# A change to a kernel

A Trainium2 kernel in raw Bass. Each change is traced through the code before it is run; then its result is given, and at the end why.

## The inputs

From the reference program:

~~~python
D_MODEL = 1024
BATCH = 1
SEQ = 1024
DEPTH = 1
GRID_W = 64
CTX_LEN = 256
CHUNK = 128
GMLP_HEADS = 4
GMLP_W = D_MODEL // 2
GMLP_DH = GMLP_W // GMLP_HEADS
MLSTM_HEADS = 4
MLSTM_W = D_MODEL // 2
MLSTM_DH = MLSTM_W // MLSTM_HEADS
D_MIX = GMLP_W + MLSTM_W
CONV_W = 3
N_EXPERTS = 16
EC_FACTOR = 2
D_EXPERT = 2 * D_MODEL
EPS = 1e-6
U_COL = 0
VG_COL = GMLP_W
Q_COL = 2 * GMLP_W
O_COL = Q_COL + MLSTM_W
K_COL = O_COL + MLSTM_W
PROJ_W = K_COL + 2 * MLSTM_W + 4 * MLSTM_HEADS
kernel_name = 'hybrid_gmlp_mlstm_expert_choice_dit_block'
_drawn_inputs = setup_inputs
def setup_inputs(seed: int = 0) -> dict:
    key = jax.random.key(seed)
    ks = jax.random.split(key, 22)
    nrm = lambda k, shape, s: jax.random.normal(k, shape, jnp.float32) * s
    f_bias = jnp.linspace(3.0, 6.0, MLSTM_HEADS, dtype=jnp.float32)
    return {
        'x': nrm(ks[0], (BATCH, SEQ, D_MODEL), 1.0),
        'c': nrm(ks[1], (BATCH, D_MODEL), 1.0),
        'ctx': nrm(ks[2], (BATCH, CTX_LEN, D_MODEL), 1.0),
        'c_ctx': nrm(ks[3], (D_MODEL,), 1.0),
        'w_mod': nrm(ks[4], (DEPTH, D_MODEL, 6 * D_MODEL), 0.5 * D_MODEL ** -0.5),
        'b_mod': nrm(ks[5], (DEPTH, 6 * D_MODEL), 0.02),
        'norm_mix_g': 1.0 + nrm(ks[6], (DEPTH, D_MODEL), 0.02),
        'w_in': nrm(ks[7], (DEPTH, D_MODEL, PROJ_W), D_MODEL ** -0.5),
        'conv_q': nrm(ks[8], (DEPTH, CONV_W, MLSTM_W), CONV_W ** -0.5),
        'conv_k': nrm(ks[9], (DEPTH, CONV_W, MLSTM_W), CONV_W ** -0.5),
        'b_igate': nrm(ks[10], (DEPTH, 2, MLSTM_HEADS), 0.1),
        'b_fgate': f_bias + nrm(ks[11], (DEPTH, 2, MLSTM_HEADS), 0.1),
        'gmlp_ws': nrm(ks[12], (DEPTH, GMLP_HEADS, CHUNK, CHUNK), CHUNK ** -0.5),
        'gmlp_bs': 1.0 + nrm(ks[13], (DEPTH, GMLP_HEADS, CHUNK), 0.02),
        'mlstm_norm_g': 1.0 + nrm(ks[14], (DEPTH, MLSTM_W), 0.02),
        'w_out': nrm(ks[15], (DEPTH, D_MIX, D_MODEL), D_MIX ** -0.5),
        'norm_ffn_g': 1.0 + nrm(ks[16], (DEPTH, D_MODEL), 0.02),
        'w_router': nrm(ks[17], (DEPTH, D_MODEL, N_EXPERTS), D_MODEL ** -0.5),
        'w_gate_e': nrm(ks[18], (DEPTH, N_EXPERTS, D_MODEL, D_EXPERT), D_MODEL ** -0.5),
        'w_up_e': nrm(ks[19], (DEPTH, N_EXPERTS, D_MODEL, D_EXPERT), D_MODEL ** -0.5),
        'w_down_e': nrm(ks[20], (DEPTH, N_EXPERTS, D_EXPERT, D_MODEL), D_EXPERT ** -0.5),
        'final_g': 1.0 + nrm(ks[21], (D_MODEL,), 0.02),
    }
def setup_inputs(seed=0):
    import zlib
    import numpy as np
    out = dict(_drawn_inputs(seed))
    spreads = {}
    factors = {'ctx': 16.374,
     'norm_mix_g': 7.75,
     'b_igate': 64.0,
     'gmlp_bs': 8.0,
     'mlstm_norm_g': 8.0,
     'norm_ffn_g': 8.0,
     'final_g': 7.372}
    for name, (base, spread) in spreads.items():
        noise = np.random.default_rng([zlib.crc32(name.encode()), seed]).standard_normal(out[name].shape)
        drawn = base * np.exp(spread * noise) if base else spread * noise
        out[name] = jnp.asarray(drawn.astype(out[name].dtype))
    for name, factor in factors.items():
        out[name] = (out[name] * factor).astype(out[name].dtype)
    return out
~~~

## The kernel

This version passes the check below. Parts that the changes do not touch are left out, as marked.

~~~python
import math
from contextlib import ExitStack
import concourse.bass as bass
from concourse import mybir
ALU = mybir.AluOpType
ACT = mybir.ActivationFunctionType
AX = mybir.AxisListType
F32 = mybir.dt.float32
F32R = mybir.dt.float32r
BF16 = mybir.dt.bfloat16
U32 = mybir.dt.uint32
P = 128
EPS = 1e-6
MASKED = -1e30
def hybrid_block(nc, x, c, ctx, c_ctx, w_mod, b_mod, norm_mix_g, w_in, conv_q, conv_k, b_igate, b_fgate,
                 gmlp_ws, gmlp_bs, mlstm_norm_g, w_out, norm_ffn_g, w_router, w_gate_e, w_up_e,
                 w_down_e, final_g, out, ffn_in, stream, modrows):
    D = x.shape[2]
    T = x.shape[1]
    TC = ctx.shape[1]
    KT = D // P
    NT = T // P
    NTC = TC // P
    NE = w_router.shape[2]
    CAP = 2 * T // NE
    H = gmlp_ws.shape[1]
    W = H * P
# ... lines 28 to 33 left out
    assert CAP == P and W == 512 and D == 1024 and H == 4
# ... lines 35 to 39 left out
    Q0, O0, K0 = 2 * W, 3 * W, 4 * W
    V0, G0 = K0 + W, K0 + 2 * W
    MODC = 6 * D // W
    MOD_A = 2 * D // W
    MOD_B = MODC - MOD_A
    MSLOT = 2
    MOD_ORDER = [0, 2, 1, 3]
    PIECES = [(("mod", i), n % 2) for n, i in enumerate(MOD_ORDER)]
# ... lines 48 to 54 stand in the diff
    ESLOT = 4
    GUC = DE // W
    DK = KT * W // D
    DC = DE // P // DK
    EC = 2 * GUC + DC
    assert EC % ESLOT == 0 and MOD_A == 4 and MOD_B == 8
    es = ExitStack()
    with es:
        def sb(st, name, shape, dt=F32):
            return st.enter_context(nc.sbuf_tensor(name, shape, dt))
        def sem(name):
            return es.enter_context(nc.semaphore(name))
        ring = sb(es, "ring", [P, MSLOT, KT, W])
        ident = sb(es, "ident", [P, P])
        ones = sb(es, "ones", [P, P])
        epsc = sb(es, "epsc", [P, 1])
        vcol = sb(es, "vcol", [P, P])
        scol = sb(es, "scol", [P, KT, 2])
        mod = sb(es, "mod", [P, 2 * KT, 2])
# ... lines 74 to 76 left out
        idx_f = sb(es, "idx_f", [P, NE])
        idx_u = sb(es, "idx_u", [P, NE], U32)
        gatec = sb(es, "gatec", [P, NE])
# ... lines 80 to 82 left out
        ymT = sb(mx, "ymT", [P, H, T])
        xs = ymT[:, :, :].rearrange("p h t -> p (h t)").rearrange("p (s d) -> p s d", s=4)
        macc = ymT[:, :, :].rearrange("p h t -> p (h t)").rearrange("p (i n) -> p i n", i=MOD_B)
        m2 = ExitStack()
        identb = sb(m2, "identb", [P, P], BF16)
        maskb = sb(m2, "maskb", [P, 2, H, P], BF16)
        zrow = sb(m2, "zrow", [ROWS, TC])
        rowU = sb(m2, "rowU", [ROWS, TA])
        rowF = sb(m2, "rowF", [ROWS, TA])
        rowB = sb(m2, "rowB", [ROWS, TA])
        rowM = sb(m2, "rowM", [ROWS, TA])
        mprev = sb(m2, "mprev", [ROWS, NB + 1])
        mprev_t = sb(m2, "mprev_t", [ROWS, NB])
        mend_t = sb(m2, "mend_t", [ROWS, NB])
        decay = sb(m2, "decay", [ROWS, NB])
        decb = sb(m2, "decb", [P, 2 * H, NB])
        colU = sb(m2, "colU", [P, NT, ROWS])
        colE = sb(m2, "colE", [P, NT, ROWS])
        colW = sb(m2, "colW", [P, NB + 1, ROWS])
        bns = sb(m2, "bns", [P, NT, H, 6])
        mv = sb(m2, "mv", [P, NT, H, 2])
        mvg = sb(m2, "mvg", [P, NT, 2])
        rsd = sb(m2, "rsd", [P, NT, H])
        floorc = sb(m2, "floorc", [ROWS, 1])
        kT = sb(m2, "kT", [P, H, T])
        kTc = sb(m2, "kTc", [P, H, TC])
        vt = sb(m2, "vt", [P, NTC + NT, H, V1])
# ... lines 110 to 127 stand in the diff
        st = sb(ml, "st", [P, 2, H, P])
        qs = sb(ml, "qs", [P, 2, H, P])
        vw = sb(ml, "vw", [P, 2, H, V1])
        den = sb(ml, "den", [P, 2, 3, H])
        ml.close()
        m2.close()
# ... lines 134 to 137 left out
        wr = sb(op, "wr", [P, KT, NE])
        xr = sb(op, "xr", [P, 2, D])
        x2 = sb(op, "x2", [P, 2, D])
        h2 = sb(op, "h2", [P, 2, D])
        h2T = sb(op, "h2T", [P, 2, KT, P])
# ... lines 143 to 148 stand in the diff
        topi = sb(op, "topi", [64, CAP], U32)
        topf = sb(op, "topf", [64, 2, CAP])
        topc = sb(op, "topc", [P, 2, 2, 32])
        topm = sb(op, "topm", [P, NE])
# ... lines 153 to 158 left out
        wh = sb(es, "wh", [P, 4, KT * W // 2], F32R)
        wl = sb(es, "wl", [P, 4, KT * W // 2], F32R)
        hidh = sb(es, "hidh", [P, DE // P, P], F32R)
        hidl = sb(es, "hidl", [P, DE // P, P], F32R)
        ring2 = sb(es, "ring2", [P, ESLOT - MSLOT, KT, W])
        sil = sb(es, "sil", [P, 2, W])
        hid = sb(es, "hid", [P, 2, W])
# ... lines 166 to 168 left out
        ps = es.enter_context(nc.psum_tensor("ps", [P, 8, 512], F32))
# ... lines 170 to 178 left out
        x_in = [sem(f"x_in{i}") for i in range(4)]
# ... lines 180 to 184 left out
        macc_in = sem("macc_in")
        macc_ready = sem("macc_ready")
        modb_done = sem("modb_done")
        modb_ready = sem("modb_ready")
        modrows_out = sem("modrows_out")
# ... lines 190 to 195 left out
        xt_ready = sem("xt_ready")
# ... lines 197 to 204 left out
        pj_done = sem("pj_done")
        pj_free = sem("pj_free")
# ... lines 207 to 211 left out
        q_ready = sem("q_ready")
# ... lines 213 to 224 left out
        s_free = sem("s_free")
# ... lines 226 to 254 left out
        x2_ready = sem("x2_ready")
        ss2_ready = sem("ss2_ready")
        h2_ready = sem("h2_ready")
        x2_out = [sem(f"x2_out{i}") for i in range(2)]
        h2_out = [sem(f"h2_out{i}") for i in range(2)]
# ... lines 260 to 265 stand in the diff
        aff_t = sem("aff_t")
        top_ready = sem("top_ready")
        top_t = sem("top_t")
        idx_ready = sem("idx_ready")
        fg_in = sem("fg_in")
        e_in = [sem(f"e_in{i}") for i in range(ESLOT)]
        hi_done = sem("hi_done")
        lo_done = sem("lo_done")
        mm_done = sem("mm_done")
# ... lines 275 to 293 left out
            def link(ins):
                n[0] += 1
                ins.then_inc(s, 1)
                eng.wait_ge(s, n[0])
# ... lines 298 to 300 left out
        whv = [wh[:, i, :] for i in range(4)]
        wlv = [wl[:, i, :] for i in range(4)]
        finv = ring2[:, :, :, :].rearrange("p s k n -> p (s k n)").rearrange("p (t d) -> p t d", t=NT)
        def eview(m):
            i = m // 2 % ESLOT
            v = (ring[:, i] if i < MSLOT else ring2[:, i - MSLOT]).rearrange("p k n -> p (k n)")
            n = KT * W // 2
            return v[:, m % 2 * n:(m % 2 + 1) * n]
        def landed_piece(eng, piece):
            eng.wait_ge(piece_in[SLOT[piece]], 16 * TURN[piece])
        mrow = kT[:, :, 0:W]
        VROW = {}
        at = 0
        for name, n in (("b_mod", 6 * KT), ("c", KT), ("c_ctx", KT), ("mix_g", KT),
                        ("conv_q", 3 * H), ("conv_k", 3 * H), ("mlstm_g", H)):
            VROW[name] = at
# ... lines 317 to 320 left out
        HALF = 512
        NH2 = T // HALF
        GROUPS = [("g", 0, 0)] + [("g", 1, h) for h in range(NH2)]
        for ct in range(H):
# ... lines 325 to 331 stand in the diff
                    "u": ("in", 0), "o": ("in", O0), "q": ("in", Q0)}
        def block_of(d, j):
            if j == 0:
                return 0, TC
            c0 = j - 1 if d == 0 else NT - j
            return TC + c0 * P, TC + (c0 + 1) * P
# ... lines 338 to 341 left out
        START = "t0 t1 t2 t3 r0 t4 t5 c0 r1 t6 t7 c1 r2 t8 t9 c2 r3 c3".split()
        STEPS = [(j, d) for j in range(NT) for d in range(2)]
        NS = len(STEPS)
# ... lines 345 to 348 left out
        ORDER = [chunk(s) for s in range(NT, NS)]
# ... lines 350 to 352 left out
        def _(pool):
            link = chain(pool, pool_step)
            for t in range(4):
                src = cf[t * P:(t + 1) * P, :] if t < NTC else xf[(t - NTC) * P:(t - NTC + 1) * P, :]
                pool.dma_start(xs[:, t, :], src).then_inc(x_in[t], 16)
            link(pool.memset(ident[:], 0.0))
            link(pool.affine_select(out=ident[:], in_=ident[:], compare_op=ALU.not_equal, fill=1.0, base=0,
# ... lines 360 to 362 left out
            pool.tensor_copy(identb[:], ident[:])
# ... lines 364 to 376 left out
            link(pool.memset(wg[:], 0.0))
# ... lines 378 to 382 left out
            for n in range(4):
                src = w_in[0][:, G0 + H * n:G0 + H * (n + 1)].rearrange("(k p) n -> p k n", p=P)
                pool.dma_start(wg[:, :, 32 * n:32 * n + H], src).then_inc(gates_in, 16)
                b = (b_igate, b_fgate)[n // 2][0, n % 2].rearrange("(h a) -> h a", a=1)
                pool.dma_start(gbias[32 * n:32 * n + H, :], b).then_inc(gates_in, 16)
            pool.dma_start(bsb[:], gmlp_bs[0].partition_broadcast(P)).then_inc(bs_in, 16)
# ... lines 389 to 403 stand in the diff
                    last = pool.affine_select(out=sel[:, H * d + h], in_=sel[:, H * d + h],
                                              compare_op=ALU.not_equal, fill=1.0, base=-(32 * d + h),
# ... lines 406 to 411 stand in the diff
                                (a2row, modrows[:, 2 * D:3 * D], s2_in), (sq, norm_ffn_g, s2_in),
                                (g2row, modrows[:, 3 * D:4 * D], g2_in)):
                pool.dma_start(dst[:], src[0].partition_broadcast(P)).then_inc(s, 16)
            for t in range(NT):
                if t >= 2:
                    pool.wait_ge(x2_ready, t - 1)
                pool.dma_start(xr[:, t % 2, :], xf[ORDER[t] * P:(ORDER[t] + 1) * P, :]).then_inc(xr_in[t % 2], 16)
            pool.wait_ge(g2_in, 16)
            pool.wait_ge(idx_ready, 1)
            pool.dma_start(fgrow[:], final_g.partition_broadcast(P)).then_inc(fg_in, 16)
            for i in range(2):
                pool.wait_ge(h2_out[i], 16 * (NT // 2))
                pool.wait_ge(x2_out[i], 16 * (NT // 2))
# ... lines 425 to 440 left out
            with pool.Fori(1, NE - 1) as e:
# ... lines 442 to 446 left out
            scatter(NE - 2)
            pool.wait_ge(added, 16 * (NE - 1))
            scatter(NE - 1)
            pool.wait_ge(added, 16 * NE)
# ... lines 451 to 457 stand in the diff
                        sp.wait_ge(moda_done, MOD_ORDER.index(i0) + 1)
                    elif k0 == "mod":
                        sp.wait_ge(macc_ready, i0 - MOD_A + 1)
                    else:
                        sp.wait_ge(pj_done, 1 + max(g for g, v in enumerate(GROUPS) if PIECE_OF.get(v[0]) == (k0, i0)))
                src = {"mod": lambda: wmod[:, :, c0 * W:(c0 + 1) * W], "in": lambda: win[:, :, c0:c0 + W],
                       "out": lambda: wout[:, :, c0 * W:(c0 + 1) * W]}[kind]()
                sp.dma_start(ring[:, slot], src).then_inc(piece_in[slot], 16)
                before[slot] = kind, c0
            def eslot(m):
                return ring[:, m] if m < MSLOT else ring2[:, m - MSLOT]
            def load(e, m):
                if m < 2 * GUC:
                    w, c0 = (w_gate_e, w_up_e)[m % 2], m // 2 * W
                    src = w[0][e, :, c0:c0 + W].rearrange("(k p) n -> p k n", p=P)
                    dst = eslot(m % ESLOT)
                else:
                    r0 = (m - 2 * GUC) * DK * P
                    src = w_down_e[0][e, r0:r0 + DK * P, :].rearrange("(k p) n -> p k n", p=P)
                    dst = eslot(m % ESLOT).rearrange("p k n -> p (k n)").rearrange("p (k n) -> p k n", k=DK)
                sp.dma_start(dst, src).then_inc(e_in[m % ESLOT], 16)
            for m in range(EC):
                if m < MSLOT:
                    sp.wait_ge(op_done, NT)
                elif m < ESLOT:
                    sp.wait_ge(ym_ready, NT)
                else:
                    sp.wait_ge(lo_done, 2 * (m - ESLOT + 1))
                load(0, m)
            with sp.Fori(1, NE) as e:
                for m in range(EC):
                    sp.wait_ge(lo_done, e * (2 * EC) + 2 * (m - ESLOT + 1))
                    load(e, m)
            sp.wait_ge(lo_done, 2 * EC * NE)
            sp.wait_ge(added, 16 * NE)
            for t in range(NT):
                sp.dma_start(finv[:, t, :], stream[t * P:(t + 1) * P, :]).then_inc(fin_in[t], 16)
            for t in range(NT):
                sp.wait_ge(fin_ready, t + 1)
                sp.dma_start(out[0][t * P:(t + 1) * P, :], finv[:, t, :]).then_inc(out_in, 16)
            sp.wait_ge(out_in, 16 * NT)
        @block.scalar
        def _(act):
# ... lines 501 to 504 left out
            for name, v in rows.items():
                n = v.shape[0] // P
                act.dma_start(vecs[VROW[name]:VROW[name] + n, :], v.rearrange("(r p) -> r p", p=P)).then_inc(vecs_in, 16)
# ... lines 508 to 513 left out
            def norm_copy(t):
                act.wait_ge(xt_ready, t + 1)
                dst = hcT[:, :, t * P:(t + 1) * P] if t < NTC else hT[:, :, (t - NTC) * P:(t - NTC + 1) * P]
                b = 2 * (t % 2)
                act.activation(dst, two(b, b + 2).rearrange("p (k t) -> p k t", k=KT), ACT.Copy).then_inc(xt_free, 1)
            for t in range(NTC + NT):
                act.wait_ge(x_in[t % 4], 16 * (t // 4 + 1))
# ... lines 521 to 523 left out
                act.activation(stat[:, 1, t:t + 1], stat[:, 0, t:t + 1], ACT.Sqrt, bias=epsc[:],
                               scale=1.0 / D).then_inc(ss_ready, 1)
# ... lines 526 to 528 left out
            act.wait_ge(xt_free, NTC + NT)
            for half in range(2):
                act.wait_ge(moda_ready, 2 * half + 2)
                for src, cond in ((hcT, 1), (hT, 0)):
                    for k in range(half * KT // 2 + 1, (half + 1) * KT // 2, 2):
                        act.activation(src[:, k], src[:, k], ACT.Identity, scale=amix[:, k, cond:cond + 1],
                                       bias=mod[:, k, cond:cond + 1]).then_inc(h_odd, 1)
            act.wait_ge(ws_t, 1)
            act.activation(wsT[:], ps[:, 6, :].rearrange("p (h q) -> p h q", h=H), ACT.Copy).then_inc(wsT_ready, 1)
            def take(g, dst, src, f=ACT.Copy):
                act.wait_ge(pj_done, g + 1)
                act.activation(dst, src, f).then_inc(pj_free, 1)
            act.wait_ge(gates_in, 8 * 16)
            for kind, blk, h in GROUPS[0:1 + NH2]:
                g = GAT[kind, blk, h]
                a, n = (0, TC) if blk == 0 else (TC + h * HALF, HALF)
                act.wait_ge(pj_done, g + 1)
                act.activation(rowU[:, a:a + n], ps[0:ROWS, g % 4, 0:n], ACT.Identity, bias=gbias[0:ROWS, :])
                act.activation(rowF[:, a:a + n], ps[64:64 + ROWS, g % 4, 0:n], ACT.Identity,
                               bias=gbias[64:64 + ROWS, :]).then_inc(pj_free, 1)
# ... lines 549 to 551 left out
            for ct in range(H):
                if ct >= 1:
                    act.wait_ge(convk_done, ct)
                g = GAT["kc", ct, 0]
                take(g, rawc[:, 1:1 + TC], ps[:, g % 4, 0:TC])
                for h in range(NH2):
                    g = GAT["k", ct, h]
                    take(g, raw[:, 1 + h * HALF:1 + (h + 1) * HALF], ps[:, g % 4, :])
                if ct >= 1:
                    act.activation(kTc[:, ct - 1], kTc[:, ct - 1], ACT.Silu)
                    act.activation(kT[:, ct - 1], kT[:, ct - 1], ACT.Silu).then_inc(k_ready, 1)
# ... lines 563 to 565 left out
            for n in range(NTC + NT):
                g = GAT[("vc", n, 0) if n < NTC else ("v", n - NTC, 0)]
# ... lines 568 to 571 left out
            act.activation(rowB[:, TC:TA], rowB[:, TC:TA], ACT.Exp, scale=-1.0, bias=floorc[:]).then_inc(rowe_ready, 1)
            act.wait_ge(roww_ready, 1)
            act.activation(rowU[:], rowU[:], ACT.Exp).then_inc(rowe_ready, 1)
            for n in range(NT):
                g = GAT["vg", n, 0]
                take(g, vg[:, n, :], ps[:, g % 4, :], ACT.Gelu_apprx_tanh)
            for ct in range(H):
                for h in range(NH2):
                    g = GAT["u", ct, h]
                    take(g, ygT[:, ct, h * HALF:(h + 1) * HALF], ps[:, g % 4, :], ACT.Gelu_apprx_tanh)
# ... lines 582 to 596 stand in the diff
                    act.wait_ge(convq_done, ct)
                for h in range(NH2):
                    g = GAT["q", ct, h]
                    take(g, raw[:, 1 + h * HALF:1 + (h + 1) * HALF], ps[:, g % 4, :])
                if ct >= 1:
# ... lines 602 to 607 stand in the diff
            act.wait_ge(colU_ready, 1)
            for s in range(NS + 4):
                if s < NS:
                    d, c0 = STEPS[s][1], chunk(s)
# ... lines 612 to 614 left out
                    for h in range(H):
                        last = act.activation(et[:, s % 2, h], ps[:, 2, h * P:(h + 1) * P], ACT.Exp,
                                              bias=colU[:, c0, 32 * d + h:32 * d + h + 1])
                    last.then_inc(e_done, 1)
                    if s < NSU:
# ... lines 620 to 623 left out
                        act.activation(kt[:, s % 2], ps[:, 0, :].rearrange("p (h d) -> p h d", h=H),
                                       ACT.Copy).then_inc(kt_c, 1)
# ... lines 626 to 632 left out
                if NT <= s - 3 < NS:
# ... lines 634 to 636 left out
                    for h in range(H):
                        last = act.activation(hs[:, c1, h], hs[:, c1, h], ACT.Identity, scale=rsd[:, c1, h:h + 1],
# ... lines 639 to 644 left out
                    act.activation(rsd[:, c1], mv[:, c1, :, 1], ACT.Sqrt, bias=epsc[:]).then_inc(hroot_ready, 1)
            def feature_copy(t):
                act.wait_ge(h2_t, t + 1)
                if t >= 2:
# ... lines 649 to 654 stand in the diff
                if t >= 1:
                    act.wait_ge(ss2_ready, t)
                else:
                    act.wait_ge(a2_ready, 1)
                link(act.activation(sq[:], x2[:, t % 2, :], ACT.Square, accum_out=stat[:, 0, t:t + 1]))
                act.activation(stat[:, 1, t:t + 1], stat[:, 0, t:t + 1], ACT.Sqrt, bias=epsc[:],
                               scale=1.0 / D).then_inc(ss2_ready, 1)
                if t >= 1:
# ... lines 663 to 687 stand in the diff
                        if not first or q >= 2:
                            act.wait_ge(hid_done, e * GUC + q - 1)
                        act.activation(sil[:, q % 2], ps[:, 2 * (q % 2), :], ACT.Silu).then_inc(sil_done, 1)
                    if m % 4 == 1 and 9 <= m < 4 * GUC + 6:
                        q = (m - 9) // 4
                        act.wait_ge(hid_t, e * GUC + q + 1)
                        act.activation(hidh[:, 4 * q:4 * q + 4], ps[:, 4, :].rearrange("p (k t) -> p k t", k=4),
# ... lines 695 to 700 stand in the diff
            with act.Fori(1, NE - 1) as e:
                expert(e, False, False)
            expert(NE - 1, False, True)
            for t in range(NT):
# ... lines 705 to 707 left out
                else:
                    act.wait_ge(hid_done, NE * GUC)
                link(act.activation(sil[:].rearrange("p a n -> p (a n)"), finv[:, t, :], ACT.Square,
                                    accum_out=stat[:, 0, t:t + 1]))
                act.activation(stat[:, 1, t:t + 1], stat[:, 0, t:t + 1], ACT.Sqrt, bias=epsc[:],
                               scale=1.0 / D).then_inc(froot_ready, 1)
        @block.tensor
        def _(pe):
            def mm(o, l, r, start, stop):
                return pe.matmul(o, l, r, start=start, stop=stop)
            pe.wait_ge(consts_in, 1)
            pe.wait_ge(vecs_in, 16 * 7)
            pe.transpose(ps[:, 4, 0:NVEC], vecs[0:NVEC, :], ident[0:NVEC, 0:NVEC]).then_inc(vec_t, 1)
            def token_tile(t):
# ... lines 722 to 724 left out
                for k in range(KT):
                    last = pe.transpose(ps[:, 2 * (t % 2) + k // 4, k % 4 * P:(k % 4 + 1) * P],
                                        xs[:, t % 4, k * P:(k + 1) * P], ident[:])
                last.then_inc(xt_ready, 1)
            def mod_rows(n):
                piece = "mod", MOD_ORDER[n]
# ... lines 731 to 754 left out
            pe.wait_ge(xt_free, NTC + NT)
# ... lines 756 to 758 left out
            def group(g):
                kind, i, h = GROUPS[g]
                if g >= 4:
                    pe.wait_ge(pj_free, g - 3)
                o = ps[:, g % 4, :]
                if kind == "g":
                    src, a, n = (hcT, 0, TC) if i == 0 else (hT, h * HALF, HALF)
                    for k in range(KT):
                        features_ready(k, min(i, 1))
                        last = mm(o[:, 0:n], wg[:, k, :], src[:, k, a:a + n], k == 0, k == KT - 1)
                    last.then_inc(pj_done, 1)
                    return
                piece = PIECE_OF[kind]
                w = ring[:, SLOT[piece]]
                first = GROUPS[g - 1][0] == "g" or PIECE_OF[GROUPS[g - 1][0]] != PIECE_OF[kind]
                if first:
                    landed_piece(pe, piece)
                for k in range(KT):
                    if kind in ("vc", "v", "vg"):
                        src = hcT if kind == "vc" else hT
                        last = mm(o, src[:, k, i * P:(i + 1) * P], w[:, k, :], k == 0, k == KT - 1)
                    elif kind == "kc":
                        last = mm(o[:, 0:TC], w[:, k, i * P:(i + 1) * P], hcT[:, k, :], k == 0, k == KT - 1)
                    else:
                        last = mm(o, w[:, k, i * P:(i + 1) * P], hT[:, k, h * HALF:(h + 1) * HALF],
                                  k == 0, k == KT - 1)
                last.then_inc(pj_done, 1)
            for g in range(GAT["vg", 0, 0]):
                group(g)
            pe.wait_ge(rowU_ready, 1)
            for n in range(NT):
                last = pe.transpose(ps[:, 4, n * ROWS:(n + 1) * ROWS], rowU[:, TC + n * P:TC + (n + 1) * P],
                                    ident[0:ROWS, 0:ROWS])
            last.then_inc(colU_t, 1)
            for g in range(GAT["vg", 0, 0], GAT["q", 0, 0]):
                group(g)
                i = g - GAT["u", 0, 0]
                if 0 <= i < MOD_B:
                    pe.wait_ge(macc_ready, i + 1)
                    if i >= 3:
                        pe.wait_ge(modb_ready, i - 2)
                    mm(ps[0:1, 5 + i % 3, :], ones[:, 0:1], macc[:, i, :], True, True).then_inc(modb_done, 1)
            pe.wait_ge(vln_ready, 1)
            pe.wait_ge(modb_ready, MOD_B)
            pe.wait_ge(wsT_ready, 1)
            for n in range(NT):
                if n >= 2:
                    pe.wait_ge(s_free, n - 1)
                for h in range(H):
                    last = mm(ps[:, 6 + n % 2, h * P:(h + 1) * P], vg[:, n, h * P:(h + 1) * P], wsT[:, h], True, True)
# ... lines 809 to 811 left out
            for n in range(NT):
                pe.transpose(ps[:, 4, n * ROWS:(n + 1) * ROWS], rowB[:, TC + n * P:TC + (n + 1) * P],
                             ident[0:ROWS, 0:ROWS])
            for n in range(NTC + NT):
# ... lines 816 to 828 stand in the diff
            for n in range(NTC):
                for h in range(H):
                    last = pe.transpose(ps[:, 2 * n, h * P:(h + 1) * P], kTc[:, h, n * P:(n + 1) * P], ident[:])
                last.then_inc(ckt_t, 1)
            pe.wait_ge(ckt_c, NTC)
            for d in range(2):
                pe.wait_ge(cvw_done, d + 1)
                for h in range(H):
                    o = ps[:, CTXBANKS[d][h // 2], h % 2 * V1:(h % 2 + 1) * V1]
                    for n in range(NTC):
                        last = mm(o, kt[:, n, h], vw[:, n, h], n == 0, n == NTC - 1)
                last.then_inc(cst_done, 1)
            def front(s):
                d, c0 = STEPS[s][1], chunk(s)
                a, b = c0 * P, (c0 + 1) * P
                if s >= 1:
                    pe.wait_ge(e_done, s)
                mm(ps[:, 2, :], identb[:], maskb[:, d].rearrange("p h t -> p (h t)"), True, False)
                for h in range(H):
                    last = mm(ps[:, 2, h * P:(h + 1) * P], sel[0:ROWS, H * d + h], rowM[:, TC + a:TC + b],
# ... lines 849 to 853 left out
                for h in range(H):
                    mm(ps[:, 3, h * P:(h + 1) * P], sel[0:ROWS, H * d + h], rowF[:, TC + a:TC + b], True, True)
                for h in range(H):
                    last = mm(ps[:, 1, h * P:(h + 1) * P], kT[:, h, a:b], qT[:, h, a:b], True, True)
# ... lines 858 to 866 left out
            def back(s):
                d, c0 = STEPS[s][1], chunk(s)
# ... lines 869 to 889 left out
            pe.wait_ge(q_ready, H)
# ... lines 891 to 893 left out
            for s in range(NS + 3):
# ... lines 895 to 898 left out
                if NT <= s - 3:
# ... lines 900 to 903 left out
                    for h in range(H):
                        last = pe.transpose(ps[:, 7, h * P:(h + 1) * P], hs[:, chunk(s - 3), h], ident[:])
                    last.then_inc(hn_t, 1)
            def y_tile(k, t):
                src = ygT if k < H else ymT
# ... lines 909 to 911 left out
            def out_projection(t):
# ... lines 913 to 918 left out
                for n in range(2):
                    for k in range(KT):
                        last = mm(ps[:, 2 * (t % 2) + n, :], y_tile(k, ORDER[t]), ring[:, SLOT["out", n], k, :],
                                  k == 0, k == KT - 1)
                last.then_inc(op_done, 1)
            def to_features(t):
# ... lines 925 to 927 left out
                for k in range(KT):
                    last = pe.transpose(ps[:, 4 + k // 4, k % 4 * P:(k % 4 + 1) * P],
                                        h2[:, t % 2, k * P:(k + 1) * P], ident[:])
                last.then_inc(h2_t, 1)
            def route(t):
                pe.wait_ge(h2_c, t + 1)
# ... lines 934 to 941 stand in the diff
                    out_projection(t)
# ... lines 943 to 948 stand in the diff
            last.then_inc(aff_t, 1)
            pe.wait_ge(top_ready, 1)
            for i in range(2):
                last = pe.transpose(ps[:, 2, 64 * i:64 * (i + 1)], topf[:, i], ident[0:64, 0:64])
            last.then_inc(top_t, 1)
            def mm3(o, lh, ll, rh, rl, start, stop):
                mm(o, ll, rh, start, False)
                mm(o, lh, rl, False, False)
                return mm(o, lh, rh, False, stop)
            def features(e, r):
                pe.wait_ge(xe_in, e * 16 + 16)
                if isinstance(e, int) and e == 0 and r == 0:
                    pe.wait_ge(idx_ready, 1)
# ... lines 962 to 964 left out
                for k in range(hk):
                    last = pe.transpose(ps[:, 7, k * P:(k + 1) * P], xe[:, (r * hk + k) * P:(r * hk + k + 1) * P],
                                        ident[:])
                last.then_inc(xe_t, 1)
            def expert(e, first, last_one):
                pe.wait_ge(xel_done, 2 * e + 2)
                for m in range(2 * EC):
                    pe.wait_ge(lo_done, e * (2 * EC) + m + 1)
                    pm, hf = m // 2, m % 2
                    if pm < 2 * GUC:
                        q = pm // 2
                        if pm % 2 == 0 and hf == 0 and (not first or q >= 2):
                            pe.wait_ge(hid_done, e * GUC + q - 1)
                        o = ps[:, 2 * (q % 2) + pm % 2, :]
                        for kk in range(KT // 2):
                            k = hf * (KT // 2) + kk
                            last = mm3(o, xeh[:, k], xel[:, k], whv[m % 4][:, kk * W:(kk + 1) * W],
                                       wlv[m % 4][:, kk * W:(kk + 1) * W], k == 0, k == KT - 1)
                    else:
                        if m == 4 * GUC and not first:
# ... lines 985 to 994 left out
                    last.then_inc(mm_done, 1)
# ... lines 996 to 1012 left out
        def _(dve):
            link = chain(dve, dve_step)
            dve.wait_ge(vec_t, 1)
            dve.tensor_copy(vcol[:, 0:NVEC], ps[:, 4, 0:NVEC]).then_inc(vcol_ready, 1)
# ... lines 1017 to 1045 left out
            dve.wait_ge(xt_free, NTC + NT)
# ... lines 1047 to 1060 left out
            dve.wait_ge(pj_free, 1 + NH2)
# ... lines 1062 to 1108 left out
            for ct in range(H):
                dve.wait_ge(pj_free, GAT["k", ct, NH2 - 1] + 1)
                link(conv(kTc[:, ct], rawc, TC, VROW["conv_k"], ct))
                conv(kT[:, ct], raw, T, VROW["conv_k"], ct).then_inc(convk_done, 1)
            dve.wait_ge(macc_in, 16)
# ... lines 1114 to 1118 left out
            dve.tensor_tensor(lat(rowU), lat(rowU), per_block(mend_t), ALU.subtract).then_inc(roww_ready, 1)
            for n in range(NT):
# ... lines 1121 to 1123 left out
                dve.wait_ge(pj_free, GAT["vg", n, 0] + 1)
# ... lines 1125 to 1135 left out
            for i in range(MOD_B):
                dve.wait_ge(modb_done, i + 1)
                last = dve.tensor_copy(macc[0:1, i, :], ps[0:1, 5 + i % 3, :]).then_inc(modb_ready, 1)
            dve.wait_ge(bs_in, 16)
            dve.wait_ge(pj_free, GAT["u", H - 1, NH2 - 1] + 1)
            for n in range(NT):
# ... lines 1142 to 1145 left out
                dve.tensor_tensor(yv, yv, tmp, ALU.mult).then_inc(s_free, 1)
# ... lines 1147 to 1150 left out
            for ct in range(H):
                dve.wait_ge(pj_free, GAT["q", ct, NH2 - 1] + 1)
                conv(qT[:, ct], raw, T, VROW["conv_q"], ct).then_inc(convq_done, 1)
# ... lines 1154 to 1174 left out
            def close_step(s):
                d, c0 = STEPS[s][1], chunk(s)
# ... lines 1177 to 1208 left out
            for s in range(NS + 4):
                if s < NS:
                    d, c0 = STEPS[s][1], chunk(s)
                    if s < NSU:
                        if s >= 2:
                            dve.wait_ge(su_done, s - 1)
                        weigh(vw[:, s % 2], NTC + c0, d).then_inc(vw_done, 1)
# ... lines 1216 to 1235 left out
                if NT <= s - 4 < NS:
                    n, c1 = s - 4 - NT, chunk(s - 4)
                    dve.wait_ge(hn_t, n + 1)
                    yv = ymT[:, :, c1 * P:(c1 + 1) * P]
                    dve.tensor_tensor(yv, yv, ps[:, 7, :].rearrange("p (h t) -> p h t", h=H),
                                      ALU.mult).then_inc(ym_ready, 1)
            def normed(t):
                dve.wait_ge(ss2_ready, t + 1)
                link(dve.reciprocal(stat[:, 2, t:t + 1], stat[:, 1, t:t + 1]))
                if t >= 2:
                    dve.wait_ge(h2_out[t % 2], 16 * (t // 2))
# ... lines 1247 to 1255 left out
            for t in range(NT):
                dve.wait_ge(op_done, t + 1)
                if t >= 2:
                    dve.wait_ge(x2_out[t % 2], 16 * (t // 2))
                dve.tensor_tensor(x2[:, t % 2], two(2 * (t % 2), 2 * (t % 2) + 2), grow[:], ALU.mult).then_inc(op_free, 1)
                dve.wait_ge(xr_in[t % 2], 16 * (t // 2 + 1))
                dve.wait_ge(op_free, t + 1)
                dve.tensor_tensor(x2[:, t % 2], x2[:, t % 2], xr[:, t % 2], ALU.add).then_inc(x2_ready, 1)
# ... lines 1264 to 1271 stand in the diff
                              ALU.subtract).then_inc(ex_arg, 1)
            dve.wait_ge(ex_done, 1)
            link(dve.tensor_reduce(srt[:, 1, :], eaff[:], AX.X, ALU.add))
            link(dve.reciprocal(srt[:, 1, :], srt[:, 1, :]))
            for q in range(2):
                n = slice(q * NT // 2, (q + 1) * NT // 2)
                last = dve.tensor_tensor(aff[:, :, q, 0:NE], eaff[:, n],
                                         srt[:, 1, n].unsqueeze(2).to_broadcast([P, NT // 2, NE]), ALU.mult)
# ... lines 1280 to 1297 left out
            ia, ib, va, vb = (topc[:, i, q, 0:NE] for i in range(2) for q in range(2))
            dve.tensor_tensor(gatec[:], va, vb, ALU.max)
            dve.tensor_tensor(topm[:], va, vb, ALU.is_ge)
            link(dve.tensor_tensor(idx_f[:], ia, ib, ALU.subtract))
            link(dve.tensor_tensor(idx_f[:], idx_f[:], topm[:], ALU.mult))
            link(dve.tensor_tensor(idx_u[:], idx_f[:], ib, ALU.add))
            dve.nop().then_inc(idx_ready, 1)
            def gather_index(e):
                dve.tensor_copy(idx_e[:, 0:1], idx_u[:, bass.ds(e, 1)]).then_inc(idxg_ready, 1)
            def features_low(e, r):
                hk = KT // 2
                dve.wait_ge(xeh_done, 2 * e + r + 1)
                dve.tensor_tensor(xel[:, r * hk:(r + 1) * hk], ps[:, 7, :].rearrange("p (k t) -> p k t", k=hk),
                                  xeh[:, r * hk:(r + 1) * hk].bitcast(F32), ALU.subtract).then_inc(xel_done, 1)
            def weighted(e, loop):
# ... lines 1313 to 1315 left out
                link2(dve.tensor_copy(gate_e[:, 0:1], gatec[:, bass.ds(e, 1)]), e)
                dve.wait_ge(mm_done, e * (2 * EC) + 2 * EC)
                dve.scalar_tensor_tensor(out=yw[:], in0=two(5, 7), scalar=gate_e[:, 0:1], in1=g2row[:],
                                         op0=ALU.mult, op1=ALU.mult).then_inc(yw_done, 1)
# ... lines 1320 to 1329 stand in the diff
                        dve.wait_ge(xe_in, e * 16 + 16)
                        gather_index(e + 1)
                    if m % 4 == 3 and 7 <= m < 4 * GUC + 4:
                        q = (m - 7) // 4
                        dve.wait_ge(sil_done, e * GUC + q + 1)
                        if not first or q >= 2:
# ... lines 1336 to 1338 left out
                    if m % 4 == 1 and 9 <= m < 4 * GUC + 6:
                        q = (m - 9) // 4
                        dve.wait_ge(hidh_done, e * GUC + q + 1)
                        dve.tensor_tensor(hidl[:, 4 * q:4 * q + 4], ps[:, 4, :].rearrange("p (k t) -> p k t", k=4),
                                          hidh[:, 4 * q:4 * q + 4].bitcast(F32), ALU.subtract).then_inc(hidl_done, 1)
                    if not last_one and m in (21, 23):
# ... lines 1345 to 1350 stand in the diff
            expert(1, False, False, True)
            with dve.Fori(2, NE - 1) as e:
                expert(e, False, False)
            expert(NE - 1, False, True)
            weighted(NE - 1, True)
# ... lines 1356 to 1361 left out
_INS = ['x', 'c', 'ctx', 'c_ctx', 'w_mod', 'b_mod', 'norm_mix_g', 'w_in', 'conv_q', 'conv_k', 'b_igate', 'b_fgate',
        'gmlp_ws', 'gmlp_bs', 'mlstm_norm_g', 'w_out', 'norm_ffn_g', 'w_router', 'w_gate_e', 'w_up_e', 'w_down_e',
        'final_g']
def kernel(**inputs):
# ... lines 1366 to 1370 left out
    for name in _INS:
        a = np.ascontiguousarray(inputs[name])
        arrays[f"in_{name}"] = a
        args.append(nc.dram_tensor(f"in_{name}", a.shape, mybir.dt.from_np(a.dtype), kind="ExternalInput").ap())
    shape = inputs["x"].shape
    out = nc.dram_tensor("out_0", shape, F32, kind="ExternalOutput").ap()
    ffn_in = nc.dram_tensor("ffn_in", shape[1:], F32, kind="Internal").ap()
    stream = nc.dram_tensor("stream", shape[1:], F32, kind="Internal").ap()
    modrows = nc.dram_tensor("modrows", (1, 4 * shape[2]), F32, kind="Internal").ap()
    hybrid_block(nc, *args, out, ffn_in, stream, modrows)
    r = run_bass_kernel_spmd(nc, [arrays], core_ids=[0])
    return r.results[0]["out_0"]
~~~

## The check

Each version is built for the chip and then run in the instruction-level simulator with its race detector on. The run must end, and the outputs must be finite and agree with the reference within bounds. A version can fail by a data race, a semaphore race, a deadlock, NaN or inf, wrong values, a read of memory that it has not written, or a refusal by the build. The simulator fills memory that was never written with NaN and refuses most reads of bytes that still belong to an earlier tile.

## Change 1, to the kernel above

~~~diff
--- before.py
+++ after.py
@@ -48,7 +48,7 @@
     PIECES += [(("in", K0), 0), (("in", V0), 1)]
     PIECES += [(("mod", MOD_A + i), 0) for i in range(4)] + [(("in", W), 0)]
     PIECES += [(("mod", MOD_A + i), 1) for i in (4, 5)] + [(("in", 0), 1)]
-    PIECES += [(("mod", MOD_A + i), 0) for i in (6, 7)] + [(("in", O0), 0), (("in", Q0), 1)]
+    PIECES += [(("mod", MOD_A + i), 0) for i in (6, 7)] + [(("in", Q0), 0), (("in", O0), 1)]
     PIECES += [(("out", 0), 0), (("out", 1), 1)]
     SLOT = dict(PIECES)
     TURN = {p: sum(s == q for _, q in PIECES[:n + 1]) for n, (p, s) in enumerate(PIECES)}
@@ -110,18 +110,18 @@
         qv = sb(m2, "qv", [P, H * T])
         qT = qv[:, :].rearrange("p (h t) -> p h t", h=H)
         vg = qv[:, :].rearrange("p (n w) -> p n w", n=NT)
+        wg = sb(m2, "wg", [P, KT, P])
+        sel = wg[:, 0:2 * H]
         pj = ExitStack()
         hT = sb(pj, "hT", [P, KT, T])
         raw = sb(pj, "raw", [P, T + 2])
         rawc = sb(pj, "rawc", [P, TC + 2])
-        wg = sb(pj, "wg", [P, KT, P])
         gbias = sb(pj, "gbias", [P, 1])
         wsT = sb(pj, "wsT", [P, H, P])
         bsb = sb(pj, "bsb", [P, H, P])
         pj.close()
         ml = ExitStack()
         hs = sb(ml, "hs", [P, NT, H, P])
-        sel = sb(ml, "sel", [P, 2 * H, P])
         state = sb(ml, "state", [P, 2, H, V1])
         kt = sb(ml, "kt", [P, 2, H, P])
         et = sb(ml, "et", [P, 2, H, P])
@@ -143,6 +143,7 @@
         sq = sb(op, "sq", [P, D])
         aff = sb(op, "aff", [P, NT // 2, 2, 32])
         eaff = sb(op, "eaff", [P, NT, NE])
+        lgT = sb(op, "lgT", [NE, NT, P])
         srt = sb(op, "srt", [P, 2, NT])
         affT = sb(op, "affT", [64, T // 2])
         topv = sb(op, "topv", [64, CAP])
@@ -260,6 +261,8 @@
         h2_t = sem("h2_t")
         h2_c = sem("h2_c")
         rt_done = sem("rt_done")
+        lg_c = sem("lg_c")
+        lg_t = sem("lg_t")
         ex_arg = sem("ex_arg")
         ex_done = sem("ex_done")
         aff_ready = sem("aff_ready")
@@ -325,7 +328,7 @@
             GROUPS += [("kc", ct, 0)] + [("k", ct, h) for h in range(NH2)]
         GROUPS += [("vc", n, 0) for n in range(NTC)] + [("v", n, 0) for n in range(NT)]
         GROUPS += [("vg", n, 0) for n in range(NT)]
-        for kind in "uoq":
+        for kind in "uqo":
             GROUPS += [(kind, ct, h) for ct in range(H) for h in range(NH2)]
         GAT = {g: n for n, g in enumerate(GROUPS)}
         PIECE_OF = {"kc": ("in", K0), "k": ("in", K0), "vc": ("in", V0), "v": ("in", V0), "vg": ("in", W),
@@ -389,15 +392,7 @@
             for t in range(4, NTC + NT):
                 pool.wait_ge(xt_ready, t - 3)
                 pool.dma_start(xs[:, t % 4, :], xf[(t - NTC) * P:(t - NTC + 1) * P, :]).then_inc(x_in[t % 4], 16)
-            pool.wait_ge(xt_ready, NTC + NT)
-            link(pool.memset(macc[:], 0.0))
-            pool.dma_start(macc[0:1].rearrange("p i n -> p (i n)"),
-                           b_mod[0:1, MOD_A * W:MODC * W]).then_inc(macc_in, 16)
-            pool.wait_ge(modb_ready, MOD_B)
-            pool.dma_start(modrows, macc[0:1].rearrange("p i n -> p (i n)")).then_inc(modrows_out, 16)
-            pool.wait_ge(pj_done, len(GROUPS))
-            pool.wait_ge(q_ready, H)
-            pool.wait_ge(s_free, NT)
+            pool.wait_ge(pj_done, 1 + NH2)
             link(pool.memset(sel[:], 0.0))
             for d in range(2):
                 for h in range(H):
@@ -406,6 +401,12 @@
                                               pattern=[[0, P]], channel_multiplier=1)
             link(last)
             pool.sem_inc(sel_ready, 1)
+            pool.wait_ge(xt_ready, NTC + NT)
+            link(pool.memset(macc[:], 0.0))
+            pool.dma_start(macc[0:1].rearrange("p i n -> p (i n)"),
+                           b_mod[0:1, MOD_A * W:MODC * W]).then_inc(macc_in, 16)
+            pool.wait_ge(modb_ready, MOD_B)
+            pool.dma_start(modrows, macc[0:1].rearrange("p i n -> p (i n)")).then_inc(modrows_out, 16)
             pool.wait_ge(ym_ready, NT)
             pool.dma_start(wr[:], w_router[0].rearrange("(k p) n -> p k n", p=P)).then_inc(wr_in, 16)
             for dst, src, s in ((grow, modrows[:, 0:D], g_in), (b2row, modrows[:, D:2 * D], s2_in),
@@ -451,7 +452,9 @@
         @block.sync
         def _(sp):
             before = {}
-            for (kind, c0), slot in PIECES:
+            for n, ((kind, c0), slot) in enumerate(PIECES):
+                if n < 2:
+                    sp.wait_ge(x_in[2 * n + 1], 16)
                 if slot in before:
                     k0, i0 = before[slot]
                     if k0 == "mod" and i0 < MOD_A:
@@ -582,15 +585,6 @@
                 if ct == 0:
                     act.wait_ge(vgstat_ready, 1)
                     act.activation(rsd[:, :, 0], mvg[:, :, 1], ACT.Sqrt, bias=epsc[:]).then_inc(vgroot_ready, 1)
-            act.wait_ge(modrows_out, 16)
-            for ct in range(H):
-                for h in range(NH2):
-                    g = GAT["o", ct, h]
-                    act.wait_ge(pj_done, g + 1)
-                    half_o = ymT[:, ct, h * HALF:(h + 1) * HALF]
-                    link(act.activation(half_o, ps[:, g % 4, :], ACT.Sigmoid))
-                    act.activation(half_o, half_o, ACT.Copy,
-                                   scale=vcol[:, VROW["mlstm_g"] + ct:VROW["mlstm_g"] + ct + 1]).then_inc(pj_free, 1)
             act.wait_ge(s_free, NT)
             for ct in range(H):
                 if ct >= 1:
@@ -602,6 +596,15 @@
                     act.activation(qT[:, ct - 1], qT[:, ct - 1], ACT.Silu).then_inc(q_ready, 1)
             act.wait_ge(convq_done, H)
             act.activation(qT[:, H - 1], qT[:, H - 1], ACT.Silu).then_inc(q_ready, 1)
+            act.wait_ge(modrows_out, 16)
+            for ct in range(H):
+                for h in range(NH2):
+                    g = GAT["o", ct, h]
+                    act.wait_ge(pj_done, g + 1)
+                    half_o = ymT[:, ct, h * HALF:(h + 1) * HALF]
+                    link(act.activation(half_o, ps[:, g % 4, :], ACT.Sigmoid))
+                    act.activation(half_o, half_o, ACT.Copy,
+                                   scale=vcol[:, VROW["mlstm_g"] + ct:VROW["mlstm_g"] + ct + 1]).then_inc(pj_free, 1)
             for n in range(NTC):
                 act.wait_ge(ckt_t, n + 1)
                 act.activation(kt[:, n], ps[:, 2 * n, :].rearrange("p (h d) -> p h d", h=H), ACT.Copy).then_inc(ckt_c, 1)
@@ -649,6 +652,9 @@
                     act.wait_ge(rt_done, t - 1)
                 act.activation(h2T[:, t % 2], two(4, 6).rearrange("p (k t) -> p k t", k=KT),
                                ACT.Copy).then_inc(h2_c, 1)
+            def logit_copy(t):
+                act.wait_ge(rt_done, t + 1)
+                act.activation(lgT[:, ORDER[t], :], ps[0:NE, 7, 0:P], ACT.Copy).then_inc(lg_c, 1)
             for t in range(NT):
                 act.wait_ge(x2_ready, t + 1)
                 act.dma_start(stream[ORDER[t] * P:(ORDER[t] + 1) * P, :], x2[:, t % 2, :]).then_inc(x2_out[t % 2], 16)
@@ -663,25 +669,31 @@
                     act.wait_ge(h2_ready, t)
                     act.dma_start(ffn_in[ORDER[t - 1] * P:(ORDER[t - 1] + 1) * P, :], h2[:, (t - 1) % 2, :]).then_inc(h2_out[(t - 1) % 2], 16)
                     feature_copy(t - 1)
+                if t >= 2:
+                    logit_copy(t - 2)
             act.wait_ge(h2_ready, NT)
             act.dma_start(ffn_in[ORDER[NT - 1] * P:(ORDER[NT - 1] + 1) * P, :], h2[:, (NT - 1) % 2, :]).then_inc(h2_out[(NT - 1) % 2], 16)
+            logit_copy(NT - 2)
             feature_copy(NT - 1)
+            logit_copy(NT - 1)
             act.wait_ge(ex_arg, 1)
             act.activation(eaff[:], eaff[:], ACT.Exp).then_inc(ex_done, 1)
-            act.wait_ge(idx_ready, 1)
             def features_high(e, r):
                 act.wait_ge(xe_t, 2 * e + r + 1)
                 hk = KT // 2
                 act.activation(xeh[:, r * hk:(r + 1) * hk], ps[:, 7, :].rearrange("p (k t) -> p k t", k=hk),
                                ACT.Copy).then_inc(xeh_done, 1)
+            def split_high(e, m, first):
+                if m % 2 == 0:
+                    pm = m // 2
+                    act.wait_ge(e_in[pm % ESLOT], e * (16 * EC // ESLOT) + 16 * (pm // ESLOT + 1))
+                if not first or m >= 4:
+                    act.wait_ge(mm_done, e * (2 * EC) + m - 3)
+                act.activation(whv[m % 4], eview(m), ACT.Copy).then_inc(hi_done, 1)
             def expert(e, first, last):
                 for m in range(2 * EC):
-                    if m % 2 == 0:
-                        pm = m // 2
-                        act.wait_ge(e_in[pm % ESLOT], e * (16 * EC // ESLOT) + 16 * (pm // ESLOT + 1))
                     if not first or m >= 4:
-                        act.wait_ge(mm_done, e * (2 * EC) + m - 3)
-                    act.activation(whv[m % 4], eview(m), ACT.Copy).then_inc(hi_done, 1)
+                        split_high(e, m, first)
                     if m % 4 == 3 and 7 <= m < 4 * GUC + 4:
                         q = (m - 7) // 4
                         act.wait_ge(mm_done, e * (2 * EC) + 4 * q + 4)
@@ -695,6 +707,9 @@
                                        ACT.Copy).then_inc(hidh_done, 1)
                     if not last and m in (21, 23):
                         features_high(e + 1, (m - 21) // 2)
+            for m in range(4):
+                split_high(0, m, True)
+            act.wait_ge(idx_ready, 1)
             features_high(0, 0)
             features_high(0, 1)
             expert(0, True, False)
@@ -816,13 +831,15 @@
                 last = pe.transpose(ps[:, 5, n * ROWS:(n + 1) * ROWS], rowU[:, n * P:(n + 1) * P],
                                     ident[0:ROWS, 0:ROWS])
             last.then_inc(cols_t, 1)
-            for g in range(GAT["q", 0, 0], len(GROUPS)):
+            for g in range(GAT["q", 0, 0], GAT["o", 0, 0]):
                 group(g)
             pe.wait_ge(sel_ready, 1)
             pe.wait_ge(s_free, NT)
             for r in range(2 * H):
                 last = mm(ps[:, 7, r * NB:(r + 1) * NB], sel[0:ROWS, r], decay[:], True, True)
             last.then_inc(cols_t, 1)
+            for g in range(GAT["o", 0, 0], len(GROUPS)):
+                group(g)
             pe.wait_ge(k_ready, H)
             pe.wait_ge(cols_ready, 1)
             pe.wait_ge(pj_free, len(GROUPS))
@@ -934,8 +951,10 @@
                 if t == 0:
                     pe.wait_ge(wr_in, 16)
                     pe.wait_ge(ym_ready, NT)
+                if t >= 1:
+                    pe.wait_ge(lg_c, t)
                 for k in range(KT):
-                    last = mm(ps[:, 7, ORDER[t] * NE:(ORDER[t] + 1) * NE], h2T[:, t % 2, k], wr[:, k, :], k == 0, k == KT - 1)
+                    last = mm(ps[0:NE, 7, 0:P], wr[:, k, :], h2T[:, t % 2, k], k == 0, k == KT - 1)
                 last.then_inc(rt_done, 1)
             for t in range(NT + 2):
                 if t < NT:
@@ -943,6 +962,10 @@
                 if t >= 2:
                     to_features(t - 2)
                     route(t - 2)
+            pe.wait_ge(lg_c, NT)
+            for n in range(NT):
+                last = pe.transpose(ps[:, 6, n * NE:(n + 1) * NE], lgT[:, n, :], ident[0:NE, 0:NE])
+            last.then_inc(lg_t, 1)
             pe.wait_ge(aff_ready, 1)
             for n in range(NT // 2):
                 last = pe.transpose(ps[0:64, 0, n * P:(n + 1) * P], aff[:, n].rearrange("p a e -> p (a e)"), ident[:])
@@ -1264,8 +1287,8 @@
                 if t >= 1:
                     normed(t - 1)
             normed(NT - 1)
-            dve.wait_ge(rt_done, NT)
-            lg = ps[:, 7, 0:NT * NE].rearrange("p (n e) -> p n e", n=NT)
+            dve.wait_ge(lg_t, 1)
+            lg = ps[:, 6, 0:NT * NE].rearrange("p (n e) -> p n e", n=NT)
             link(dve.memset(aff[:], 0.0))
             link(dve.tensor_reduce(srt[:, 0, :], lg, AX.X, ALU.max))
             dve.tensor_tensor(eaff[:], lg, srt[:, 0, :].unsqueeze(2).to_broadcast([P, NT, NE]),
@@ -1320,10 +1343,13 @@
             def link2(ins, e):
                 ins.then_inc(gate_ready, 1)
                 dve.wait_ge(gate_ready, e + 1)
+            def split_low(e, m):
+                dve.wait_ge(hi_done, e * (2 * EC) + m + 1)
+                dve.tensor_tensor(wlv[m % 4], eview(m), whv[m % 4].bitcast(F32), ALU.subtract).then_inc(lo_done, 1)
             def expert(e, first, last_one, second=False):
                 for m in range(2 * EC):
-                    dve.wait_ge(hi_done, e * (2 * EC) + m + 1)
-                    dve.tensor_tensor(wlv[m % 4], eview(m), whv[m % 4].bitcast(F32), ALU.subtract).then_inc(lo_done, 1)
+                    if not first or m >= 2:
+                        split_low(e, m)
                     if m == 3 and not first:
                         weighted(e - 1, not second)
                     if m == 5 and not last_one:
@@ -1345,6 +1371,11 @@
                         features_low(e + 1, (m - 21) // 2)
             dve.wait_ge(idx_ready, 1)
             dve.tensor_copy(idx_e[:, 0:1], idx_u[:, 0:1]).then_inc(idxg_ready, 1)
+            for i in range(2):
+                dve.wait_ge(x2_out[i], 16 * (NT // 2))
+                dve.wait_ge(h2_out[i], 16 * (NT // 2))
+            for m in range(2):
+                split_low(0, m)
             features_low(0, 0)
             features_low(0, 1)
             expert(0, True, False)
~~~

### Trace

1. The diff in order.
- PIECES: Q0 goes to ring slot 0, O0 to slot 1.
- `wg` moves from `pj` to `m2`, and `sel` becomes a view of it.
- `lgT` [16, 8, 128] is new in `op`, with semaphores `lg_c` and `lg_t`.
- GROUPS run u, q, o.
- Pool builds `sel` before `macc`, and three waits go.
- SP waits on `x_in[1]` and `x_in[3]` for its first two pieces.
- ACT: the o block moves behind q, `logit_copy` is added, and four `split_high` calls precede `idx_ready`.
- PE: q groups, then decay products, then o groups. Router logits land transposed in bank 7 and are transposed back into bank 6.
- DVE reads bank 6, and two `split_low` calls precede `features_low`.

2. Ring slots. Does a load land on weights still in use? Q0 follows mod piece 7 of part B in slot 0 and waits `macc_ready` 8. O0 follows `("in", 0)` in slot 1 and waits for the last u group. `out 0` follows Q0 and waits for the last q group; `out 1` waits for the last o group. Each `pj_done` wait is computed by `max(g ...)` over the new GROUPS. SP's wait on `x_in[3]` >= 16 could also see t = 7's increment, but that load is issued after `xt_ready` >= 4, so t = 3 has landed. Pool issues loads 0..3 without waiting, so no cycle forms.

3. `sel` over `wg`. `wg` is [128, 8, 128] and 2H = 8, so the view covers all of it. Its readers are the "g" groups, numbers 0, 1, 2. Pool waits `pj_done` >= 1 + NH2 = 3, the increment of the third group's last matmul. The memset is ordered after every read. Those three groups need no `macc` data, so moving `macc` behind this wait closes no cycle: DVE first waits `macc_in` after the k convolutions. PE waits `sel_ready` before the decay products, and `sel` stays live in `m2` through the scan.

4. The removed Pool waits (`pj_done` all, `q_ready`, `s_free`). Their later beneficiary is the `wr` DMA and its fellows, which still wait `ym_ready` NT. Those increments follow `hn_t`, and PE reached it after `pe.wait_ge(pj_free, len(GROUPS))` and `q_ready` H.

5. Group order. ACT takes g, k, v, vg, u, q, o, exactly GROUPS, so `pj_free` numbers match. ACT's `s_free` NT wait follows u; PE's gate products precede its q groups, so they are reached. The 8 `modb` products fall on u groups 0..7, before `GAT["q",0,0]`. `qT` aliases `vg`, but q's raw rows are taken only after `s_free` 8. The o writes into `ymT` wait `modrows_out` 16. Bank 7 for decay is free after `s_free`. PE then needs o's `pj_free`, supplied by ACT after `convq_done` H, which needs only q groups.

6. Question: DVE leaves the q convolutions while PE may still read `hT` for o; does it write `ml` bytes over `hT`? `hT` spans 0..32768 of `pj`. With `sel` gone and V1 = 129: `hs` to 16384, `state` to 20512, `kt` to 24608, `et` to 28704, `st` to 32800, `qs` to 36896, `vw` to 41024. The context `vw` writes thus land past `hT` and `raw` (ends at 36872), on `rawc`, `gbias`, `wsT` and `bsb`, whose reads are done by `s_free`. `kt` is written by ACT after `ckt_t`, behind PE's `pj_free` wait. State results need `cst_done`, later still. DVE's lines 1154 to 1174 are left out.

7. Router operands. Stationary `wr[:, k, :]` [128, 16], moving `h2T` [128, 128], output [16, 128] in bank 7: logits transposed. `ps[0:NE, 7, 0:P]` goes to `lgT[:, ORDER[t], :]`; ORDER visits all 8 chunks, so all of `lgT` is written. The transpose [16, 128] with a 16x16 identity gives [128, 16] at columns 16n of bank 6, and DVE's view has the same (n, e) layout. DVE takes only one PSUM tensor, as the Trainium skill's PSUM page demands.

8. Router handshake. First trip: route(0) has no `lg_c` wait. route(1) waits `lg_c` 1 from logit_copy(0), which ACT runs in trip 2 after feature_copy(1), needing `h2_t` 2 from PE trip 3, which comes before route(1). Middle: route(4) waits `lg_c` 4; ACT trip 5 does feature_copy(4), then logit_copy(3), needing `rt_done` 4, already given in PE trip 5. Last: ACT does logit_copy(6) (`rt_done` 7, PE trip 8), feature_copy(7), logit_copy(7). PE trip 9 gets `h2_c` 8 and `lg_c` 7. No cycle, and bank 7 write and read alternate. Bank 6 is next written by expert 0's down products, past `idx_ready`.

9. Early `split_high`. Counts: four `hi_done`, then `expert(0, True, ...)` skips m < 4, so m = 4 gives the fifth. `e_in[0]` and `e_in[1]` need only `op_done` 8. DVE: two `lo_done`, resuming at m = 2. SP's m = 4 load needs `lo_done` 2. No doubled or missing count.

10. Does early `wh` or `wl` overwrite live `op` data? `wh` is 32 KiB and `wl` slots 0, 1 are 16 KiB. ACT has seen `h2_ready` 8 and `rt_done` 8, so `ymT`, row vectors, `xr` and `wr` are finished; only x2/h2 DMAs and top-k buffers could be live. The four allocations' worth of lines before `wh`, and the lines before `wr`, are left out, so exact addresses cannot be fixed. DVE waits `x2_out` and `h2_out` at 64 before touching `wl`, matching four DMAs each; that suits a layout in which `wl`, not `wh`, covers x2 and h2. The top buffers are past 48 KiB of `op` if three row vectors precede `wr`.

11. Space. `m2` gains 4 KiB, while `pj` and `ml` each lose 4 KiB, so both peaks stay. `lgT` adds 4096 bytes to `op`, about 54.6 to 58.6 KiB with those rows. `ring2`, loaded at `ym_ready`, must lie beyond it. With four 4 KiB buffers before `wh` and 32 KiB in `mx`, it begins near 64 KiB of `op`. This rests on left-out lines; no printed line contradicts it.

12. Weighing. The printed counts, banks and layouts close. The riskiest access is the early `wh`/`wl` writing over `op`, closed for DVE by the `x2_out`/`h2_out` waits and for ACT only by `h2_ready`, `rt_done` and placement. A race through an unseen overlap remains the main alternative. The forecast is a pass.

Verdict before the run: it passes the check (chance of passing: 77 in 100).

### Result

The version passed the check.

## Why change 1 passed

A near version failed with a data race:

~~~text
RaceCondition: Single-core race (core 0)
WRITE(wl) without proper synchronization with prior op READ(x2) that updates x2_out1 to 64, but this WRITE only waited on x2_out1 >= 48. The prior op is SDMA packets on HWDGE queue of Activation (qActDynamicHW) engines 0,1,2,3,4,5,6,7,8,9,10,11,12,13,14,15 (#21 on engine 0).
Prior Instruction I-1001 : ACT DMACopy wait:S[x2_ready]>=8 out=[dt.float32@stream_set:[[1024, 128], [1, 1024]]] in=[dt.float32@x2_set+1024:[[2048, 128], [1, 1024]]] queue=qActDynamicHW mode=Copy oob_is_err=True cce_op=AluOpType.bypass single_packet=False ant_dge_precooked=True  update:S[x2_out1]+=16
[cut]
~~~

From that version to this one:

~~~diff
--- before.py
+++ after.py
@@ -1372,4 +1372,7 @@
             dve.wait_ge(idx_ready, 1)
             dve.tensor_copy(idx_e[:, 0:1], idx_u[:, 0:1]).then_inc(idxg_ready, 1)
+            for i in range(2):
+                dve.wait_ge(x2_out[i], 16 * (NT // 2))
+                dve.wait_ge(h2_out[i], 16 * (NT // 2))
             for m in range(2):
                 split_low(0, m)
~~~

The easiest place to break was moving expert 0's first weight splits ahead of its features. `wl` reuses bytes of `x2`, as the message shows; `x2` and `h2` are still being read by DMAs to `stream` and `ffn_in`.

Before the change, DVE ran `features_low(0, ...)` first. That waited on `xeh_done`, hence `xe_t` and `xe_in`, and (likely, as the gather itself is left out) on Pool's waits for `16 * (NT // 2)` on `x2_out` and `h2_out`. `split_low(0, m)` now runs before that chain. DVE's own last loop wait is `16 * (t // 2)` with t = 7, only 48, while the fourth DMA on `x2_out1` brings 64. `idx_ready` carries no completion of these DMAs.

The near version lacked the four waits and failed exactly so: WRITE(wl) against READ(x2), "only waited on x2_out1 >= 48". Here DVE waits for 64 on both `x2_out` and both `h2_out` before `for m in range(2): split_low(0, m)`. The rule that a DMA is finished only at its full semaphore increment is in the Trainium skill's DMA page; the overlap comes from the message.

ACT's early `wh` writes have no such wait. They follow `h2_ready` and `rt_done`, and the pass shows no conflict; their exact placement is in left-out lines.

On a chip. No chip run of this version is shown, and a pass in the simulator leaves that open.

The trace in hindsight. The forecast was right. Step 10 decided it: it picked the early `wh`/`wl` writes and the waits at 64, and inferred that `wl` covers `x2`, which the near message confirms; `h2` under `wl` is shown by no message.

One claim there is false: "only x2/h2 DMAs and top-k buffers could be live". After ACT's `ex_done`, DVE still reads `eaff` and writes `srt` and `aff`, so these are live too; under the layout the trace assumes they lie beyond `wh`.

Steps 6, 10 and 11 rest partly on left-out lines: V1 = 129, DVE's lines before the scan, three row vectors, four buffers before `wh`. The pass settles for the checker that no such overlap or space fault arises.

To carry over. When writes to a buffer that reuses another's bytes are moved ahead of a handshake, check whether that handshake also carried the wait for outgoing DMAs, and compare the engine's own waits with the last DMA's full count (here 48 against 64).
